# A change to a kernel

A Trainium2 kernel in raw Bass. Each change is traced through the code before it is run; then its result is given, and at the end why.

## The inputs

From the reference program:

~~~python
D_MODEL = 1024
BATCH = 1
SEQ = 512
DEPTH = 2
GLA_HEADS = 4
GLA_DK = 64
GLA_DV = 128
GLA_RANK = 16
GLA_TAU = 16.0
GLA_CHUNK = 64
DIFF_HEADS = 4
DIFF_DH = 64
DIFF_DV = 2 * DIFF_DH
Q_BLOCK = 128
REL_BUCKETS = 32
REL_MAX_DIST = 128
N_GROUPS = 4
EXPERTS_PER_GROUP = 8
N_EXPERTS = N_GROUPS * EXPERTS_PER_GROUP
TOP_K = 2
D_EXPERT = D_MODEL // 2
RMS_EPS = 1e-6
GLA_QK_W = GLA_HEADS * GLA_DK
GLA_V_W = GLA_HEADS * GLA_DV
DIFF_QK_W = DIFF_HEADS * 2 * DIFF_DH
DIFF_V_W = DIFF_HEADS * DIFF_DV
IN_SPLITS = (GLA_QK_W, GLA_QK_W, GLA_V_W, GLA_V_W, GLA_RANK, GLA_RANK,
             DIFF_QK_W, DIFF_QK_W, DIFF_V_W, D_MODEL, D_MODEL)
D_IN = GLA_QK_W * 2 + GLA_V_W * 2 + GLA_RANK * 2 + DIFF_QK_W * 2 + DIFF_V_W + D_MODEL * 2
HEAD_DIM = 64
D_MIX = D_MODEL
N_Q_HEADS = 8
N_KV_HEADS = 2
GQA_GROUP = N_Q_HEADS // N_KV_HEADS
ATTN_W = N_Q_HEADS * HEAD_DIM
KV_W = N_KV_HEADS * HEAD_DIM
N_SG_HEADS = 4
SG_W = N_SG_HEADS * HEAD_DIM
SG_CHUNK = 128
N_CONV_GROUPS = 4
def setup_inputs(seed=0):
    out = dict(first_inputs(seed))
    for name, value in second_inputs(seed + 1).items():
        if name != "x":
            out[name + "_2"] = value
    return out
def setup_inputs(seed=0):
    import zlib
    import numpy as np
    out = dict(_drawn_inputs(seed))
    spreads = {}
    factors = {'gla_b_up': 4.742,
     'gla_norm_g': 3.679,
     'diff_qnorm_g': 7.592,
     'diff_knorm_g': 8.0,
     'diff_lambda': 5.028,
     'diff_subnorm_g': 3.385,
     'b_router_group': 8.0,
     'b_router_expert': 5.876,
     'norm1_g_2': 3.873,
     'q_norm_g_2': 8.0,
     'k_norm_g_2': 8.0,
     'sg_norm_g_2': 8.0,
     'norm2_g_2': 5.01}
    for name, (base, spread) in spreads.items():
        noise = np.random.default_rng([zlib.crc32(name.encode()), seed]).standard_normal(out[name].shape)
        drawn = base * np.exp(spread * noise) if base else spread * noise
        out[name] = __import__('jax').numpy.asarray(drawn.astype(out[name].dtype))
    for name, factor in factors.items():
        out[name] = (out[name] * factor).astype(out[name].dtype)
    return out
~~~

## The kernel

This version passes the check below. Parts that the changes do not touch are left out, as marked.

~~~python
import math
from contextlib import ExitStack
import numpy as np
import concourse.bass as bass
from concourse import mybir
ALU = mybir.AluOpType
ACT = mybir.ActivationFunctionType
F32R = mybir.dt.float32r
F32 = mybir.dt.float32
I32 = mybir.dt.int32
AX_X = mybir.AxisListType.X
P = 128
D = 1024
KD = D // P
SEQ = 512
NT = SEQ // P
DEPTH = 2
# ... lines 18 to 24 left out
LAM_INIT = [0.8 - 0.6 * math.exp(-0.3 * l) for l in range(DEPTH)]
# ... lines 26 to 60 left out
class Signal:
    def __init__(self, sem, per, credit=0):
        self.sem, self.per, self.credit, self.given = sem, per, credit, 0
# ... lines 64 to 66 left out
    def at(self, step, n):
        return step * self.per + (self.credit + n)
class Tickets:
    def __init__(self, order, done, freed):
        self.index = {name: n for n, (name, *_) in enumerate(order)}
        self.order, self.done, self.freed = order, done, freed
        count, last, self.nth, self.banks, self.priors = {}, {}, {}, {}, {}
        for n, (name, who, *bank) in enumerate(order):
            count[who] = count.get(who, 0) + 1
            self.nth[name] = count[who]
            self.banks[name] = bank[0] if bank else n % 8
            self.priors[name] = last.get(self.banks[name])
            last[self.banks[name]] = name
    def bank(self, name):
        return self.banks[name]
# ... lines 82 to 85 left out
    def by(self, name):
        return self.freed[self.order[self.index[name]][1]]
# ... lines 88 to 99 left out
def order_a():
    t = [(("ada", 0), "V"), (("ada", 1), "V"), (("n1",), "V"), (("ada", 2), "V"), (("ada", 3), "V")] + [(("par",), "V"), (("adt", 0), "V"), (("nb",), "V"), (("lr",), "A"), (("gk", 0), "A")]
    t += [(("z", d, p), "V", bank) for (p, d), bank in zip(((0, 0), (0, 1), (1, 0), (1, 1)), (2, 3, 4, 7))]
# ... lines 103 to 106 left out
    def kv(p):
        return [(("kv", p, d, j), "V") for d in range(2) for j in range(4)]
    def a(p):
        return [(("a", p, hh, tt), "V") for tt in range(2) for hh in range(2)]
# ... lines 111 to 117 left out
    for i in range(len(seq) + 2):
        if i < len(seq):
            t += [(("L", i, c), "V") for c in range(2)]
        if i >= 2:
            beside = [(("T", i - 2), "A"), (branch(i), "A" if branch(i)[0] == "ga" else "V")]
# ... lines 123 to 127 left out
        if late_ada(i):
            t += [(("ada", late_ada(i)), "V")]
        if i == LAST_STEP - 1:
            t += [(("adt", 1), "V")]
    t += [(("gb", 0), "A"), (("on", HEADS - 1), "A")]
    t += [(("gb", m), "A") for m in range(1, 8)] + [(("yb", m), "V") for m in range(8)]
    for m in range(KD):
        t += [(("wo", m), "V", m % 2)]
        if m == 0:
            t += [(("sh",), "V", 6)]
        if m == 5:
            t += [(("tm", i), "A", (2, 3, 4, 7)[i]) for i in range(4)]
    t += [(("n2",), "V", 6), (("rt",), "V", 5)]
    t += [(("tm", 4 + i), "A", (0, 1, 2, 6)[i]) for i in range(4)]
    t += [(("pos",), "V", 5), (("g2",), "V", 3), (("adt", 2), "V", 4)]
    t += [(("yt", i), "V", i) for i in range(8)]
# ... lines 144 to 168 left out
def order_b():
    t = [(("par", 0), "V"), (("par", 1), "V"), (("n1",), "V"), (("kk",), "A"), (("su", 0), "V"), (("v",), "A"), (("nb", 0), "A")]
    t += [(("ss", 0), "V"), (("sw", 0), "V"), (("su", 1), "V"), (("vt",), "A")]
    t += [(("q", 0), "A"), (("rk",), "V"), (("q", 1), "A"), (("ss", 1), "V"), (("sw", 1), "V"), (("q", 2), "A"), (("ss", 2), "V"), (("sw", 2), "V")]
    t += [(("q", 3), "A"), (("ss", 3), "V"), (("sw", 3), "V"), (("k", 0), "A"), (("k", 1), "A"), (("ss", 4), "V"), (("sw", 4), "V")]
    for j in range(PAIRS + 3):
# ... lines 175 to 178 left out
        if 2 <= j < PAIRS + 2:
            t += [(("T", j - 2, 0), "A", 4), (("T", j - 2, 1), "V", 5)]
        if spread_of(j) is not None:
            t += [(("rb", spread_of(j)), "V", 6)]
        t += [(name, "A" if name[0] == "sv" else "V", 7) for name in filled(j)]
        if j in BESIDE:
            t += [(BESIDE[j], "V" if BESIDE[j][0] == "mix" else "A", 6)]
    t += [(("rb", 3), "V", 7)] + [(("wo", m), "V", m % 6) for m in range(KD)] + [(("n2",), "V", 6), (("nb", 1), "V", 7)]
    for i in range(KF):
        t += [(("ug", i), "V", (2 * i + 2) % 8), (("uv", i), "V", (2 * i + 3) % 8)]
    t += [(("dn", m), "V", (2 * KF + 2 + m) % 8) for m in range(KD)]
    return t
UPS = [(2 * n, 2) for n in range(KF // 2 - 1)] + [(KF - 2, 1), (KF - 1, 1)]
def blocks_b():
# ... lines 193 to 195 left out
    b += [(("dn", m), ("dn", m), s) for m, s in enumerate((0, 1, 2, 0, 1, 2, 1, 2))]
# ... lines 197 to 202 left out
def size_b(name):
    return {"up": lambda j: 2 * P * UPS[j][1] * KD, "dn": lambda j: KF * P}.get(name[0], lambda j: SLOT)(name[1])
# ... lines 205 to 214 left out
        before = [last for _, last, s, _ in self.blocks[:n] if s == self.slot(name)]
# ... lines 216 to 225 left out
def program(nc, ctx, inp, out):
    def sb(name, shape, dt=F32):
        return ctx.enter_context(nc.sbuf_tensor("s_" + name, shape, dt))
    def sem(name):
        return ctx.enter_context(nc.semaphore(name))
    psum = ctx.enter_context(nc.psum_tensor("psum", [P, 8, 512], F32))
    xT = sb("xT", [P, KD, SEQ])
    at = nc.sbuf_base
    hT = sb("hT", [P, KD, SEQ])
# ... lines 235 to 250 left out
    ident = sb("ident", [P, P])
# ... lines 252 to 279 left out
    lit = sb("lam_init", [P, DEPTH])
# ... lines 281 to 331 left out
    ada_rows = [[T[:, k, :] for k in range(4)] + [U[:, 8 + k, :] for k in range(4)], [hT[:, k, :] for k in range(KD)]]
# ... lines 333 to 349 left out
    hid = [hT[:, k, :] for k in range(KD)] + [slot_rows[:, k, :] for k in range(KD)] + [U[:, 16 + k, :] for k in range(6)]
# ... lines 351 to 374 left out
    def sig(name, per, credit=0):
        return Signal(sem(name), per, credit)
    TA = Tickets(ta, sig("a_tickets_done", len(ta)),
                 {"V": sig("a_freed_by_vector", counts(ta, "V"), 2 * NT - 1), "A": sig("a_freed_by_scalar", counts(ta, "A"))})
    TB = Tickets(tb, sig("b_tickets_done", len(tb), len(tb)),
                 {"V": sig("b_freed_by_vector", counts(tb, "V"), KD), "A": sig("b_freed_by_scalar", counts(tb, "A"))})
# ... lines 381 to 430 left out
    m_x_turned, m_xsT_copied = sig("m_x_turned", 1, 2), sig("m_xsT_copied", 2, 2)
    m_in_read = [sig(f"m_in_weights_read{j}", 1, 2) for j in range(2)]
    m_down_made = sig("m_down_made", 1, 2)
    m_silu_made, m_act_made = sig("m_silu", 1, 1), sig("m_act", 1, 2)
    m_act_turned, m_actT_copied = sig("m_act_turned", 1, 2), sig("m_actT", 1, 1)
    m_ys_made = sig("m_ys", 1, 2)
    m_scattered = [sem(f"m_scattered{u}") for u in range(2)]
    params_in_b = sig("b_params_in", 10 * 16, 10 * 16)
    tables_in = sig("b_tables_in", 6 * 16)
    rope_in = sig("b_rope_in", 3 * 16)
    h_high_b = sig("b_h_high", 2 * KD)
    weights_high, weights_low = sig("b_weights_high", len(SPLIT_B)), sig("b_weights_low", len(SPLIT_B))
    x_squared_b = sig("b_x_squared", 2 * KD)
    root_taken_b = sig("b_root", 8)
    inverse_made = sig("b_inverse_roots", 3)
    squares_added = sig("b_squares_added", 2)
    h_low_b = sig("b_h_low", 2 * KD)
    head_squared_b = sig("b_head_squared", 5)
    query_made = sig("b_query_made", 4)
    sv_squared = sig("b_sv_squared", NT)
    sv_mean = sig("b_sv_mean", 1)
    sv_normed = sig("b_sv_normed", NT)
    max_negated_b = sig("b_negated_max", PAIRS)
    sums_inverted = sig("b_sums_inverted", 4)
    gated, convolved = sig("b_gated", 2), sig("b_convolved", 2)
    mix_high, mix_low = sig("b_mix_high", KD), sig("b_mix_low", KD)
    up_centre, up_mixed = sig("b_up_centre", 2 * KF), sig("b_up_mixed", 2 * KF)
# ... lines 458 to 464 stand in the diff
    def high_of(n):
        return rank_high[:, 0:KD * 2 * RANK] if n == 0 else parts[:, 4 + n % 2, :]
    def slot_parts(s):
        return parts[:, s, :].rearrange("p (k n) -> p k n", k=KD)
    def slot_view(s, k, n):
        return ring[:, s, 0:k * n].rearrange("p (k n) -> p k n", k=k)
    def wview(R, name, k, n):
        return slot_view(R.slot(name), k, n)
    def flat(units):
        return units.rearrange("p a s -> p (a s)")
    def tok(t, n=1):
        return slice(t * P, (t + n) * P)
    block = ctx.enter_context(nc.Block())
    @block.sync
    def _(sp):
        def kn(w, c0, n):
            return w.rearrange("(k p) n -> p k n", p=P)[:, :, c0:c0 + n]
        for t in range(NT):
            sp.dma_start(flat(hT[:, 2 * t:2 * t + 2]), inp["x"][0, tok(t), :]).then_inc(x_in[t], 16)
        sp.wait_ge(cells_zero, 1)
        def source_a(name, l):
            kind, j = name[0], name[1] if len(name) > 1 else 0
            if kind == "ada":
                return KD, 512, kn(inp["w_ada"][l], 512 * j, 512)
            if kind == "lr":
                return KD, 32, kn(inp["w_in"][l], C_LR, 32)
            if kind in ("ya", "yb"):
# ... lines 492 to 510 left out
        with sp.Fori(0, DEPTH) as l:
# ... lines 512 to 541 left out
            sp.dma_start(hT[:], columns[1]).then_inc(ada_in[1].sem, ada_in[1].more(16))
# ... lines 543 to 560 left out
                e = sp.value_load(block_expert[0:1, bass.ds(i + (NEXP - 1), 1)], min_val=0, max_val=NEXP - 1)
                expert(l, number + (i + LASTS), e, 1, 0, False)
        total = sp.value_load(cells[0:1, 0:1], min_val=0, max_val=2 * BLOCKS)
        with sp.Fori(0, DEPTH) as l:
            for name, *_ in RB.blocks:
                s = RB.slot(name)
                if name == ("in", 0):
                    sp.wait_ge(y_loaded[NT - 1].sem, y_loaded[NT - 1].at(DEPTH, 0))
                    settle(sp)
                if name == ("in", 2):
                    sp.wait_ge(y_summed.sem, y_summed.at(DEPTH, -1))
                reader = RB.reader_before(name)
                if reader is None:
                    sp.wait_ge(freed_in_m[s % 3].sem, freed_in_m[s % 3].at(total + FIRSTS * DEPTH, s // 3 - 1))
                    settle(sp)
                    sp.wait_ge(TB.done.sem, l * TB.done.per + (TB.index[RB.reader_last(s)] + 1))
                else:
                    sp.wait_ge(TB.done.sem, TB.done_at(l, reader))
                settle(sp)
                j = name[1]
                if name[0] in ("in", "wo"):
                    src = inp["w_in_2" if name[0] == "in" else "w_out_2"][l]
                    sp.dma_start(slot_view(s, KD, 512), kn(src, 512 * j, 512)).then_inc(weights_in_b[s], 16)
                elif name[0] == "up":
                    i, n = UPS[j]
                    v = slot_view(s, KD, 2 * P * n)
                    for c in range(2):
# ... lines 588 to 597 stand in the diff
        def did(ins):
            n[0] += 1
            ins.then_inc(setup_c, 1)
            pool.wait_ge(setup_c, n[0])
        pool.dma_start(prow[0:KD, 0, :], inp["c"][0].rearrange("(k p) -> k p", p=P)).then_inc(setup_d, 16)
        pool.dma_start(flat(U[0:BUCKETS, 0:2]), inp["buckets"]).then_inc(setup_d, 16)
        pool.dma_start(U[0:BUCKETS, 2, 0:HEADS], inp["rel_bias"]).then_inc(setup_d, 16)
        pool.iota(cells[:], pattern=[[0, 2]], base=0, channel_multiplier=0).then_inc(cells_zero, 1)
        did(pool.memset(ident[:], 0.0))
        did(pool.affine_select(out=ident[:], in_=ident[:], compare_op=ALU.not_equal, fill=1.0, base=0, pattern=[[-1, P]], channel_multiplier=1))
        did(pool.memset(ones[:], 1.0))
        did(pool.memset(cact[:], 0.0))
        did(pool.memset(halves[:], 0.0))
        did(pool.memset(halves[0:64, 0:64], 1.0))
        did(pool.memset(halves[64:P, 64:P], 1.0))
        did(pool.memset(keep[:], 1.0))
        did(pool.memset(keep[:].rearrange("p (n c) -> p n c", c=CH)[:, :, 0:1], 0.0))
        did(pool.memset(tri[:], 1.0))
        did(pool.affine_select(out=tri[:], in_=tri[:], compare_op=ALU.is_gt, fill=0.0, base=0, pattern=[[1, P]], channel_multiplier=-1))
        did(pool.iota(iota_i[:], pattern=[[0, 2], [1, CAP]], base=0, channel_multiplier=0))
        did(pool.tensor_copy(iota0[:], iota_i[:]))
        did(pool.memset(wup[:], 0.0))
        did(pool.memset(aT[:], 0.0))
        for m, op, sign in ((maskf, ALU.is_ge, 1), (maskb, ALU.is_gt, -1)):
            did(pool.memset(T[:, 0, 0:P], 0.0))
            did(pool.memset(T[0:64, 0, 0:64], 1.0))
            did(pool.memset(T[64:P, 0, 64:P], 1.0))
# ... lines 625 to 641 left out
        for l0 in range(DEPTH):
# ... lines 643 to 675 left out
        for h in range(HEADS):
            pool.dma_start(rel_dram[h], flat(U[:, 8 + 2 * h:10 + 2 * h])).then_inc(m_scattered[h % 2], 16)
        with pool.Fori(0, DEPTH) as l:
# ... lines 679 to 723 left out
            load_params(DEPTH - 1 - l)
# ... lines 725 to 756 left out
        pool.wait_ge(params_in.sem, (DEPTH + 1) * params_in.per)
        for l in range(DEPTH):
            for s in (params_in_b, rope_in, tables_in, weights_low):
                s.given = 0
            if l == DEPTH - 1:
                params_in_b.given = params_in_b.per
# ... lines 763 to 774 left out
            pool.wait_ge(TB.freed["V"].sem, TB.freed["V"].at(l, 0))
# ... lines 776 to 784 left out
            for n in range(2, len(SPLIT_B)):
                low_part(n)
                if n == 2 and l < DEPTH - 1:
# ... lines 788 to 791 left out
    def _(pe):
# ... lines 793 to 804 left out
        for j in range(8):
            if j % 2 == 0:
                pe.wait_ge(x_in[j // 2], 16)
            rows = flat(hT[:, 2 * (j // 2):2 * (j // 2) + 2])
            for f in range(4):
                last = pe.transpose(psum[:, j, tok(f)], rows[:, tok(4 * (j % 2) + f)], ident[:])
# ... lines 811 to 813 left out
        pe.transpose(psum[:, 2, 0:KD], prow[0:KD, 0, :], ident[0:KD, 0:KD]).then_inc(setup_p, 1)
        pe.wait_ge(setup_v, 9)
        pe.wait_ge(setup_a, 1)
        for h in range(HEADS):
            for c in range(2):
                last = mm(psum[:, 2 * h + c, :], U[0:BUCKETS, 3, tok(h)], U[0:BUCKETS, c, :], True, True)
            last.then_inc(setup_p, 1)
        pe.wait_ge(setup_a, 1 + HEADS)
        with nc.Fori(0, DEPTH, engines=[mybir.EngineType.PE], hint_back_edge=True) as l:
            pe.wait_ge(TA.freed["V"].sem, l * TA.freed["V"].per + 1)
            def opened(name):
# ... lines 825 to 827 left out
                else:
                    pe.wait_ge(TA.freed["V"].sem, l * TA.freed["V"].per + max(TA.bank(name), 1))
                return psum[:, TA.bank(name), :]
# ... lines 831 to 861 left out
            def turn_ada(half, last):
                o = opened(("adt", half))
                pe.wait_ge(TA.by(("ada", last)).sem, TA.freed_at(l, ("ada", last)))
                done(pe.transpose(o[:, 0:P], T[:, 0, 0:P], ident[:]))
# ... lines 866 to 876 left out
            done(pe.transpose(o[:, 0:NPA], prow[0:NPA, 0, :], ident[0:NPA, 0:NPA]))
# ... lines 878 to 880 left out
            for t in range(NT):
                last = mm(o[:, tok(t)], stat[:, 8 + t:9 + t].to_broadcast([P, P]), ident[:], True, True)
# ... lines 883 to 920 left out
            def turn_kend(p):
                for d in range(2):
                    o = opened(("kt", p, d))
                    pe.wait_ge(end_keys_made.sem, end_keys_made.at(l, 2 * p + d + 1))
                    for t in range(NT):
                        last = pe.transpose(o[:, tok(t)], kend[:, d, tok(t)], ident[:])
# ... lines 927 to 1012 left out
            def turn_weights(j):
                o = opened(("T", j))
                pe.wait_ge(weights_made.sem, weights_made.at(l, j + 1))
                for k in range(NT):
                    last = pe.transpose(o[:, tok(k)], pe_[:, j % 2, 0, tok(k)], ident[:])
# ... lines 1018 to 1071 left out
            def turn_rows(half):
                for t in range(NT):
                    o = opened(("tm", 4 * half + t))
                    for f in range(4):
                        last = pe.transpose(o[:, tok(f)], xT[:, 4 * half + f, tok(t)], ident[:])
                    done(last)
            def route(k):
                pe.wait_ge(TA.by(("wo", k)).sem, TA.freed_at(l, ("wo", k)))
                for t in range(NT):
                    last = mm(logits[:, 36 * t:36 * t + 36], xT[:, k, tok(t)], router[:, k, :], k == 0 and t == 0, k == KD - 1 and t == NT - 1)
# ... lines 1082 to 1115 left out
            def last_ada(x):
                pe.wait_ge(ada_in[x].sem, ada_in[x].at(l, ada_in[x].per))
# ... lines 1118 to 1130 left out
            def indices(number, e, u):
# ... lines 1132 to 1134 left out
                for t in range(NT):
                    last = mm(psum[:, 7, 0:3], pick[u % 2][:, t, :], vals[:, t, e, :], t == 0, t == NT - 1)
                last.then_inc(m_index_made.sem, m_index_made.more())
            def turn_x(number, count, u):
                pe.wait_ge(m_gathered[u % 2], count * 16 + 16)
                pe.wait_ge(m_xsT_copied.sem, m_xsT_copied.at(number, 2 * u))
                for k in range(4):
                    last = pe.transpose(psum[:, 2, tok(k)], xs[u % 2][:, tok(k)], ident[:])
                last.then_inc(m_x_turned.sem, m_x_turned.more())
            def gate_up(made, number, count, u, prior=-1):
                for j in range(2):
# ... lines 1146 to 1150 left out
                    for k in range(4):
                        if k % 2 == 0:
                            pe.wait_ge(weights_in_m[2 * s + k // 2], count * 16 + 16)
                        for c in range(2):
                            half = slice(CAP * c, CAP * c + CAP)
                            both = w[:, k, :].rearrange("p (h f) -> p h f", h=2)[:, :, 256 * c:256 * c + 256]
                            last = mm(psum[half, u, :].rearrange("p (h f) -> p h f", h=2), xsT[u][:, k, CAP * j:CAP * j + CAP],
                                      both, j == 0 and k == 0, j == 1 and k == 3)
                    last.then_inc(m_in_read[j].sem, m_in_read[j].more())
            def down(made, count, u, prior=-1):
                pe.wait_ge(m_act_made.sem, m_act_made.at(made, u + 1))
                pe.wait_ge(m_actT_copied.sem, m_actT_copied.at(made, u))
                for k in range(2):
                    last = pe.transpose(psum[:, 4, tok(k)], act[u][:, tok(k)], ident[:])
# ... lines 1165 to 1169 left out
                for k in range(4):
                    if k % 2 == 0:
                        pe.wait_ge(weights_in_m[2 * s + k // 2], count * 16 + 16)
                    for c in range(2):
                        last = mm(psum[CAP * c:CAP * c + CAP, 5 + u, :], actT[u][:, k % 2, CAP * (k // 2):CAP * (k // 2) + CAP],
# ... lines 1175 to 1205 left out
            done(pe.transpose(o[:, 0:P], T[:, 0, 0:P], ident[:]))
            for i in range(2 * NT):
                o = opened(("yt", i))
                pe.wait_ge(y_summed.sem, y_summed.at(l, i // 2 + 1))
                for f in range(4):
                    last = pe.transpose(o[:, tok(f)], y01[i // 2][0][:, tok(4 * (i % 2) + f)], ident[:])
                done(last)
        with pe.Fori(0, DEPTH) as l:
            pe.wait_ge(TB.freed["V"].sem, TB.freed["V"].at(l, 0))
            def opened(name):
# ... lines 1216 to 1218 left out
                return psum[:, TB.bank(name), :]
            def done(last):
                last.then_inc(TB.done.sem, TB.done.more())
            def block_parts(name):
                n = SPLIT_B.index(name)
                pe.wait_ge(weights_high.sem, weights_high.at(l, n + 1))
                k = KF if name[0] == "dn" else KD
# ... lines 1226 to 1262 left out
            def spread(name, at, heads):
                o = opened(name)
                for t in range(NT):
                    for c in range(heads):
                        a, width = at + heads * t + c, P // heads
                        last = mm(o[width * c:width * c + width, tok(t)], few[:, a:a + 1].to_broadcast([P, width]), ident[:], True, True)
# ... lines 1269 to 1283 left out
            for c in range(2):
                o = opened(("par", c))
                done(pe.transpose(o[:, 0:NPB[c]], prow_b[c][0:NPB[c], :], ident[0:NPB[c], 0:NPB[c]]))
# ... lines 1287 to 1295 left out
            for t in range(NT):
                last = pe.transpose(o[:, tok(t)], v_raw[:, tok(t)], ident[:])
# ... lines 1298 to 1306 left out
            for g in range(2):
                o = opened(("k", g))
                pe.wait_ge(TB.by(("rk",)).sem, TB.freed_at(l, ("rk",)))
                for hh in range(2):
                    last = mm(o[64 * hh:64 * hh + 64, :], ident[:, 64 * g:64 * g + 64], T[:, 3, :], True, True)
# ... lines 1312 to 1338 left out
            for j in range(PAIRS + 3):
# ... lines 1340 to 1351 left out
                if 2 <= j < PAIRS + 2:
                    for c in range(2):
                        o = opened(("T", j - 2, c))
                        pe.wait_ge(TB.by(("L", j - 2, c)).sem, TB.freed_at(l, ("L", j - 2, c)))
                        for k in range(NT):
                            last = pe.transpose(o[:, tok(k)], bp[:, 2 * (j % 2) + c, tok(k)], ident[:])
# ... lines 1358 to 1360 left out
                if j in FILL:
                    name, a, b = FILL[j]
                    w = block_parts(("in", 2 if name[0] in ("sv", "cb") else 3))
                    o = opened(name) if a == 0 else psum[:, TB.bank(name), :]
# ... lines 1365 to 1377 left out
                if j in BESIDE:
                    kind = BESIDE[j][0]
                    o = opened(BESIDE[j])
                    if kind == "ws":
                        pe.wait_ge(tables_in.sem, tables_in.at(l, 6 * 16))
                        for h in range(4):
                            last = pe.transpose(o[:, tok(h)], wsr[:, h, :], ident[:])
                    elif kind == "svt":
                        x = BESIDE[j][1]
                        pe.wait_ge(TB.by(("sv", 1)).sem, TB.freed_at(l, ("sv", 1)))
                        for y in range(2):
                            for f in range(2):
                                last = pe.transpose(o[:, 256 * y + P * f:256 * y + P * f + P], sv_raw[:, f, tok(2 * x + y)], ident[:])
# ... lines 1391 to 1411 left out
                pe.wait_ge(inverse_made.sem, inverse_made.at(l, 3))
                spread(("nb", 1), 8, 1)
            for n, (i, many) in enumerate(UPS):
                w = block_parts(("up", n))
                tiles = [((kind, i + x), P * many * c + P * x) for x in range(many) for c, kind in enumerate(("ug", "uv"))]
                if i == 0:
                    names, cols = zip(*tiles[:3])
                    first_tiles(names, w, cols, 1, up_rows, (sums_of_x, spread_factor))
                    tiles = tiles[3:]
                for name, c0 in tiles:
                    fm_parts(name, w, c0, up_rows)
            hid_rows = (hid_hi, hid_lo)
            for m in range(KD):
                w = block_parts(("dn", m))
                if m == 0:
                    o = opened(("dn", 0))
                    for k in range(EARLY):
                        pe.wait_ge(hidden_low.sem, hidden_low.at(l, k + 1))
                        for b in range(2):
                            mm(o, w[0][:, k, :], hid_rows[b][k], k == 0 and b == 0, False)
                    low_of_block(w)
                    for k in range(EARLY):
                        mm(o, w[1][:, k, :], hid_rows[0][k], False, False)
                    for k in range(EARLY, KF):
                        pe.wait_ge(hidden_low.sem, hidden_low.at(l, k + 1))
                        for x, (a, b) in enumerate(TERMS):
                            last = mm(o, w[a][:, k, :], hid_rows[b][k], False, k == KF - 1 and x == 2)
# ... lines 1439 to 1448 stand in the diff
        for s in (m_take_written, m_put_written, m_act_made, m_actT_copied, y_summed):
            ve.sem_inc(s.sem, s.credit)
        for j in range(8):
            ve.wait_ge(setup_p, 1 + j)
            ve.tensor_copy(xT[:, 4 * (j % 2):4 * (j % 2) + 4, tok(j // 2)],
                           psum[:, j, :].rearrange("p (f s) -> p f s", f=4)).then_inc(setup_v, 1)
        ve.wait_ge(setup_d, 48)
        ve.tensor_copy(U[0:BUCKETS, 3, :].rearrange("p (h m) -> p h m", h=HEADS),
                       U[0:BUCKETS, 2, 0:HEADS].rearrange("p (h c) -> p h c", c=1).to_broadcast([BUCKETS, HEADS, P])).then_inc(setup_v, 1)
        ve.wait_ge(started, 1)
        ve.wait_ge(setup_p, 9 + HEADS)
        for u in range(2):
            ve.memset(xs[u], 0.0).then_inc(setup_v, 1)
        ve.wait_ge(setup_v, 11)
        ve.memset(sc[:, 39:40], 0.0).then_inc(TA.freed["V"].sem, 2 * NT - 1)
        with nc.Fori(0, DEPTH, engines=[mybir.EngineType.DVE], hint_back_edge=True) as l:
            linkA.given = 0
            def link(ins):
                ins.then_inc(linkA.sem, linkA.more())
                ve.wait_ge(linkA.sem, linkA.at(l, linkA.given))
            def done(name):
                ve.wait_ge(TA.done.sem, TA.done_at(l, name))
                return psum[:, TA.bank(name), :]
            def inverse_of_root(name):
                root = norm_roots[NORMS.index(name)]
                ve.wait_ge(TA.by(name).sem, TA.freed_at(l, name))
                link(ve.reciprocal(root, root))
                return root
            ve.memset(T[:, 3, :], 0.0)
            for t in range(NT):
                ve.wait_ge(x_squared.sem, x_squared.at(l, t + 1))
                ve.tensor_reduce(T[:, 1, tok(t)], hT[:, :, tok(t)].rearrange("p k s -> p s k"), AX_X, ALU.add).then_inc(squares_summed.sem, squares_summed.more())
# ... lines 1481 to 1506 left out
            for k in range(KD):
                ins = ve.scalar_tensor_tensor(out=hT[:, k, :], in0=xT[:, k, :], scalar=s1[:, k:k + 1], in1=o, op0=ALU.mult, op1=ALU.mult)
# ... lines 1509 to 1512 left out
            for k in range(KD):
                ve.wait_ge(h_high_a.sem, h_high_a.at(l, k + 1))
                ve.scalar_tensor_tensor(out=h_low[:, k, :], in0=hT[:, k, :], scalar=mod[:, k:k + 1], in1=h_hi[:, k, :].bitcast(F32),
# ... lines 1516 to 1680 left out
            for m in range(KD):
                ve.scalar_tensor_tensor(out=xT[:, m, :], in0=done(("wo", m)), scalar=mod[:, 16 + m:17 + m], in1=xT[:, m, :], op0=ALU.mult, op1=ALU.add).then_inc(TA.by(("wo", m)).sem, TA.by(("wo", m)).more())
# ... lines 1683 to 1742 left out
            def write_take(number, count, u):
# ... lines 1744 to 1746 left out
                ve.tensor_scalar(take_at[:, u % 2, :], psum[:, 7, 0:1], 2.0, half_row[:, 0:1], ALU.mult, ALU.add).then_inc(m_take_written.sem, m_take_written.more())
            def write_put(number, count, u):
                ve.wait_ge(m_index_made.sem, m_index_made.at(number, u + 1))
                ve.wait_ge(m_scattered[u % 2], count * 16 + 32)
                ve.tensor_scalar(put_at[:, u % 2, :], psum[:, 7, 1:2], 2.0, half_row[:, 0:1], ALU.mult, ALU.add).then_inc(m_put_written.sem, m_put_written.more())
                ve.tensor_copy(gsl[:, u % 2:u % 2 + 1], psum[:, 7, 2:3]).then_inc(m_put_written.sem, m_put_written.more())
# ... lines 1753 to 1789 left out
            def multiply(made, u, prior=-1):
                ve.wait_ge(m_silu_made.sem, m_silu_made.at(made, u + 1))
                ve.wait_ge(m_act_turned.sem, m_act_turned.at(made, u + prior))
                ve.tensor_tensor(act[u], sil[u], psum[:, u, 256:512], ALU.mult).then_inc(m_act_made.sem, m_act_made.more())
            def turned_act(made, u, prior=-1):
                ve.wait_ge(m_act_turned.sem, m_act_turned.at(made, u + 1))
                ve.wait_ge(m_down_made.sem, m_down_made.at(made, u + prior))
                ve.tensor_copy(actT[u][:, :, :], psum[:, 4, 0:256].rearrange("p (k s) -> p k s", k=2)).then_inc(m_actT_copied.sem, m_actT_copied.more())
# ... lines 1798 to 1854 left out
            for t in range(NT):
                if t < NT - 1:
                    add_rows(t + 1)
                for i in (2 * t, 2 * t + 1):
                    o = done(("yt", i))
                    for f in range(4):
                        k = 4 * (i % 2) + f
                        ins = ve.scalar_tensor_tensor(out=xT[:, k, tok(t)], in0=o[:, tok(f)], scalar=mod[:, 40 + k:41 + k], in1=xT[:, k, tok(t)], op0=ALU.mult, op1=ALU.add)
                    ins.then_inc(TA.by(("yt", i)).sem, TA.by(("yt", i)).more())
        ve.wait_ge(params_in.sem, (DEPTH + 1) * params_in.per)
        ve.wait_ge(TA.freed["V"].sem, DEPTH * TA.freed["V"].per + (2 * NT - 1))
        ve.memset(sc[:, 39:40], 0.0).then_inc(TB.freed["V"].sem, KD)
        links = [0]
        for l in range(DEPTH):
            linkB.given = 0
            for s in (TB.freed["V"], inverse_made, h_low_b, query_made, sv_mean, max_negated_b, sums_inverted, gated, convolved,
# ... lines 1871 to 1875 left out
            def done(name):
                ve.wait_ge(TB.done.sem, TB.done_at(l, name))
                return psum[:, TB.bank(name), :]
# ... lines 1879 to 1882 left out
            def low_of_rows(which, rows, gain, m):
                ve.wait_ge(h_high_b.sem, h_high_b.at(l, KD * which + m + 1))
                ve.scalar_tensor_tensor(out=rows[1][m], in0=xT[:, m, :], scalar=par[:, gain + m:gain + m + 1], in1=rows[0][m].bitcast(F32),
# ... lines 1886 to 1940 left out
            for j in range(PAIRS + 3):
                if j < PAIRS:
# ... lines 1943 to 1945 left out
                    link(ve.tensor_reduce(few[:, 152 + b:154 + b], psum[:, b:b + 2, :], AX_X, ALU.max))
# ... lines 1947 to 2004 left out
            for m in range(KD):
                ve.tensor_tensor(xT[:, m, :], done(("wo", m)), xT[:, m, :], ALU.add).then_inc(TB.by(("wo", m)).sem, TB.by(("wo", m)).more())
                if m >= 2:
                    add_square(squares_2, l, 1, m - 1)
                if m >= 1:
                    low_of_rows(1, up_rows, PB["n2"], m - 1)
            add_square(squares_2, l, 1, KD - 1)
            low_of_rows(1, up_rows, PB["n2"], KD - 1)
            inverse_of_root(1, ("n2",))
            ve.tensor_copy(token_factor, done(("nb", 1))).then_inc(TB.by(("nb", 1)).sem, TB.by(("nb", 1)).more())
            ve.wait_ge(TB.by(("nb", 1)).sem, TB.freed_at(l, ("nb", 1)))
            def low_hidden(k):
                ve.wait_ge(hidden_high.sem, hidden_high.at(l, k + 1))
                ve.tensor_tensor(hid_lo[k], hid[k], hid_hi[k].bitcast(F32), ALU.subtract).then_inc(hidden_low.sem, hidden_low.more())
            for i in range(KF):
                for c, kind in enumerate(("ug", "uv")):
                    n = 2 * i + c
                    o = product[n % 2]
                    ve.tensor_tensor(o, done((kind, i)), token_factor, ALU.mult).then_inc(TB.by((kind, i)).sem, TB.by((kind, i)).more())
                    b = n % 4
                    w = [par[:, PB[f"f{tap}"] + KF * c + i:PB[f"f{tap}"] + KF * c + i + 1] for tap in (0, 2)]
                    ve.wait_ge(up_centre.sem, up_centre.at(l, n + 1))
                    link(ve.scalar_tensor_tensor(out=up_t[:, b, 1:SEQ], in0=o[:, 0:SEQ - 1], scalar=w[0], in1=up_t[:, b, 1:SEQ], op0=ALU.mult, op1=ALU.add))
                    ve.scalar_tensor_tensor(out=up_t[:, b, 0:SEQ - 1], in0=o[:, 1:SEQ], scalar=w[1], in1=up_t[:, b, 0:SEQ - 1], op0=ALU.mult, op1=ALU.add).then_inc(up_mixed.sem, up_mixed.more())
                ve.wait_ge(up_silu.sem, up_silu.at(l, i + 1))
                ve.wait_ge(up_mixed.sem, up_mixed.at(l, 2 * i + 2))
                ve.tensor_tensor(hid[i], up_t[:, (2 * i) % 4, :], up_t[:, (2 * i + 1) % 4, :], ALU.mult).then_inc(hidden_made.sem, hidden_made.more())
                if 1 <= i <= EARLY:
                    low_hidden(i - 1)
            for k in range(EARLY, KF):
# ... lines 2035 to 2043 stand in the diff
            return ae.activation(o, i, ACT.Copy) if scale is None else ae.activation(o, i, ACT.Copy, scale=scale)
        for s in (m_silu_made, m_xsT_copied, m_ys_made):
            ae.sem_inc(s.sem, s.credit)
        ae.wait_ge(setup_p, 9)
        ae.activation(cact[:, :, 32], psum[:, 2, 0:KD], ACT.Silu).then_inc(setup_a, 1)
        for h in range(HEADS):
            ae.wait_ge(setup_p, 10 + h)
            copy(U[:, 8 + 2 * h:10 + 2 * h], psum[:, 2 * h:2 * h + 2, :]).then_inc(setup_a, 1)
        with nc.Fori(0, DEPTH, engines=[mybir.EngineType.Activation], hint_back_edge=True) as l:
            settle(ae)
            before = ae.value_load(cells[0:1, 0:1], min_val=0, max_val=2 * BLOCKS)
            def done(name):
                ae.wait_ge(TA.done.sem, TA.done_at(l, name))
                return psum[:, TA.bank(name), :]
            def squares(first, ready, rows=hT):
                for k in range(KD):
                    ready(k)
                    ae.activation(rows[:, k, :], xT[:, k, :], ACT.Square).then_inc(x_squared.sem, x_squared.more())
            def square_head(name, raw, copied=None):
                k = NORMS.index(name)
                if copied:
                    ae.wait_ge(TA.by(copied).sem, TA.freed_at(l, copied))
                if 2 <= k < 12:
                    ae.wait_ge(TA.done.sem, TA.done_at(l, NORMS[k - 2]))
                ae.activation(norm_squares[k], raw, ACT.Square).then_inc(head_squared.sem, head_squared.more())
            def take_root(name):
# ... lines 2070 to 2074 left out
            def high_part(n):
# ... lines 2076 to 2081 left out
                copy(high_of(n)[:, 0:size], ring[:, s, 0:size]).then_inc(weights_high_a.sem, weights_high_a.more())
            for t in range(NT):
                ae.wait_ge(TA.freed["V"].sem, l * TA.freed["V"].per + (2 * t + 1))
                ae.activation(hT[:, :, tok(t)], xT[:, :, tok(t)], ACT.Square).then_inc(x_squared.sem, x_squared.more())
# ... lines 2086 to 2089 left out
            for k in range(KD):
# ... lines 2091 to 2094 left out
                ae.activation(h_hi[:, k, :], hT[:, k, :], ACT.Identity, bias=mod[:, k:k + 1], scale=1.0).then_inc(h_high_a.sem, h_high_a.more())
# ... lines 2096 to 2098 left out
            copy(T[0:2 * RANK, 3, :], done(("lr",))[0:2 * RANK, :]).then_inc(TA.by(("lr",)).sem, TA.by(("lr",)).more())
            def copy_gqk(n, name):
                copy((gk + gq)[n], done(name), 0.125 if n >= 2 else None).then_inc(TA.by(name).sem, TA.by(name).more())
# ... lines 2102 to 2119 left out
            for t in range(NT):
                copy(gv[:, t, :], done(("gv", t))).then_inc(TA.by(("gv", t)).sem, TA.by(("gv", t)).more())
            def copy_kt(p):
                for d in range(2):
# ... lines 2124 to 2126 left out
                    copy(kendT[:, d, :, :], o.rearrange("p (t f) -> p t f", t=NT)).then_inc(TA.by(("kt", p, d)).sem, TA.by(("kt", p, d)).more())
            def silu_gg(i):
                ae.activation(oa[:, i, :], done(("gg", i)), ACT.Silu).then_inc(TA.by(("gg", i)).sem, TA.by(("gg", i)).more())
            def copy_o(p):
                for hh in range(2):
                    copy(raw_o[:, 2 * p + hh, :], done(("o", p, hh))).then_inc(TA.by(("o", p, hh)).sem, TA.by(("o", p, hh)).more())
            def copy_dq(i):
                copy(dq[:, i, :], done(("dq", i))).then_inc(TA.by(("dq", i)).sem, TA.by(("dq", i)).more())
# ... lines 2135 to 2155 left out
            for tile, sums in KEYS_VALUES:
# ... lines 2157 to 2160 left out
                copy((dk if kind == "dk" else dv)[:, i, :], done(tile)).then_inc(TA.by(tile).sem, TA.by(tile).more())
# ... lines 2162 to 2165 left out
            for i in range(HEADS * NT + 2):
# ... lines 2167 to 2176 left out
                if i >= 2:
                    j = i - 2
                    def copy_turned():
# ... lines 2180 to 2182 left out
                        copy(wT[:, :, tok(j % NT)], o.rearrange("p (k s) -> p k s", k=NT)).then_inc(TA.by(("T", j)).sem, TA.by(("T", j)).more())
                    if i > 2:
                        copy_turned()
                    if branch(i)[0] == "ga":
                        m = branch(i)[1]
                        copy(mrg[m], done(("ga", m))).then_inc(TA.by(("ga", m)).sem, TA.by(("ga", m)).more())
# ... lines 2189 to 2194 left out
                    if j % NT == NT - 1:
                        copy(dq[:, j // NT, :], done(("pv", j // NT))).then_inc(TA.by(("pv", j // NT)).sem, TA.by(("pv", j // NT)).more())
                if 4 <= i < 4 + HEADS:
                    ae.wait_ge(head_normed.sem, head_normed.at(l, i - 3))
                    copy(oa_hi[i - 4], oa[:, i - 4, :]).then_inc(branch_high.sem, branch_high.more())
# ... lines 2200 to 2214 left out
            for m in range(8):
# ... lines 2216 to 2220 left out
                if m < HEADS:
                    ae.wait_ge(head_normed.sem, head_normed.at(l, 13 + m))
                    copy(dq_hi[m], dq[:, m, :]).then_inc(dq_high.sem, dq_high.more())
            high_part(13)
            for m in range(8):
                ae.wait_ge(TA.by(("yb", m)).sem, TA.freed_at(l, ("yb", m)))
                copy(h_hi[:, m, :], mrg[m]).then_inc(merged_high.sem, merged_high.more())
# ... lines 2228 to 2233 left out
            for i in range(2 * NT):
# ... lines 2235 to 2238 left out
                copy(h2t[t][:, 512 * half:512 * half + 512], done(("tm", i)), stat[:, 8 + t:9 + t]).then_inc(TA.by(("tm", i)).sem, TA.by(("tm", i)).more())
            ae.wait_ge(router_diff.sem, router_diff.at(l, 2))
            ae.activation(W[:, 228:232], W[:, 228:232], ACT.Exp).then_inc(router_exp.sem, router_exp.more())
            def copy_x(made, number, u, prior=-1):
                ae.wait_ge(m_x_turned.sem, m_x_turned.at(number, u + 1))
                ae.wait_ge(m_in_read[1].sem, m_in_read[1].at(made, u + prior))
                for j in range(2):
                    for k in range(4):
                        slots, f = slice(P * k + CAP * j, P * k + CAP * j + CAP), 4 * j + k
                        ins = ae.activation(xsT[u % 2][:, k, CAP * j:CAP * j + CAP], psum[:, 2, slots], ACT.Identity,
                                            bias=mod[:, 24 + f:25 + f], scale=s1[:, 8 + f:9 + f])
                    ins.then_inc(m_xsT_copied.sem, m_xsT_copied.more())
            def silu(made, u, prior=-1):
                ae.wait_ge(m_in_read[1].sem, m_in_read[1].at(made, u + 1))
                ae.wait_ge(m_act_made.sem, m_act_made.at(made, u + prior))
                ae.activation(sil[u], psum[:, u, 0:256], ACT.Silu).then_inc(m_silu_made.sem, m_silu_made.more())
            def scale_y(made, number, count, u):
# ... lines 2256 to 2258 left out
                ae.activation(ys[u], psum[:, 5 + u, :], ACT.Copy, scale=gsl[:, u:u + 1]).then_inc(m_ys_made.sem, m_ys_made.more())
# ... lines 2260 to 2288 left out
        with ae.Fori(0, DEPTH) as l:
            def done(name):
                ae.wait_ge(TB.done.sem, TB.done_at(l, name))
                return psum[:, TB.bank(name), :]
            def take_root(freed, out, mean):
                ae.wait_ge(TB.by(freed).sem, TB.freed_at(l, freed))
                ae.activation(few[:, out:out + mean[1]], few[:, mean[0]:mean[0] + mean[1]], ACT.Sqrt).then_inc(root_taken_b.sem, root_taken_b.more())
            def high_part(n):
# ... lines 2297 to 2301 left out
                else:
                    ae.wait_ge(TB.done.sem, l * TB.done.per + (TB.index[last] + 1))
                copy(parts[:, 4 + n % 2, 0:size], ring[:, s, 0:size]).then_inc(weights_high.sem, weights_high.more())
            def take(name, place, scale=None):
                copy(place, done(name), scale).then_inc(TB.by(name).sem, TB.by(name).more())
# ... lines 2307 to 2320 left out
            for k in range(KD):
                copy(h_hi[:, k, :], xT[:, k, :], par[:, PB["n1"] + k:PB["n1"] + k + 1]).then_inc(h_high_b.sem, h_high_b.more())
            for k in range(KD):
                ae.activation(squares_1[k], xT[:, k, :], ACT.Square).then_inc(x_squared_b.sem, x_squared_b.more())
# ... lines 2325 to 2331 left out
            for t in range(NT):
                ins = copy(bv[:, t, :], o[:, tok(t)], few[:, 8 + t:9 + t])
# ... lines 2334 to 2346 left out
            for j in range(PAIRS + 3):
                if j < PAIRS:
# ... lines 2349 to 2351 left out
                    for c in range(2):
# ... lines 2353 to 2356 left out
                        ae.activation(bp[:, b + c, :], psum[:, b + c, :], ACT.Exp, bias=few[:, 156 + b + c:157 + b + c], scale=few[:, r:r + 1],
# ... lines 2358 to 2360 left out
                if 2 <= j < PAIRS + 2:
# ... lines 2362 to 2365 left out
                    copy(bwT[0][:, :, tok(t)], o.rearrange("p (k s) -> p k s", k=NT)).then_inc(TB.by(("T", j - 2, 0)).sem, TB.by(("T", j - 2, 0)).more())
# ... lines 2367 to 2384 left out
                for k in MIX_SPLIT.get(j, ()):
# ... lines 2386 to 2393 left out
                    copy(h_hi[:, k, :], mix[k]).then_inc(mix_high.sem, mix_high.more())
            for k in range(KD):
                if k == 4:
                    high_part(6)
                ae.wait_ge(TB.by(("wo", k)).sem, TB.freed_at(l, ("wo", k)))
                ae.activation(squares_2[k], xT[:, k, :], ACT.Square).then_inc(x_squared_b.sem, x_squared_b.more())
                copy(up_rows[0][k], xT[:, k, :], par[:, PB["n2"] + k:PB["n2"] + k + 1]).then_inc(h_high_b.sem, h_high_b.more())
            take_root(("n2",), 4, (0, 4))
            high_part(7)
            def high_hidden(k):
                ae.wait_ge(hidden_made.sem, hidden_made.at(l, k + 1))
                copy(hid_hi[k], hid[k]).then_inc(hidden_high.sem, hidden_high.more())
            starts = {i: n for n, (i, _) in enumerate(UPS)}
            for i in range(KF):
                if i in starts and starts[i]:
                    high_part(7 + starts[i])
                for c, kind in enumerate(("ug", "uv")):
                    n = 2 * i + c
                    ae.wait_ge(TB.by((kind, i)).sem, TB.freed_at(l, (kind, i)))
                    if i >= 2:
                        ae.wait_ge(hidden_made.sem, hidden_made.at(l, i - 1))
                    col = PB["f1"] + KF * c + i
                    ae.activation(up_t[:, n % 4, :], product[n % 2], ACT.Copy, scale=par[:, col:col + 1]).then_inc(up_centre.sem, up_centre.more())
                ae.wait_ge(up_mixed.sem, up_mixed.at(l, 2 * i + 1))
                ae.activation(up_t[:, (2 * i) % 4, :], up_t[:, (2 * i) % 4, :], ACT.Silu).then_inc(up_silu.sem, up_silu.more())
                if 1 <= i <= EARLY:
                    high_hidden(i - 1)
            for k in range(EARLY, KF):
                high_hidden(k)
                if k == 15:
# ... lines 2424 to 2429 stand in the diff
              h_scaled, root_inverse, squares_summed, z_negabs, z_log, decay_summed, decay_exp, keys_queries_decayed, end_keys_made,
              head_squared, head_normed, lambda_dots, lambda_exp, max_negated, exps_made, weights_made, router_exp,
              router_diff, selected, routed, more_blocks, y_summed, h_high_a, h_low_a, weights_high_a, weights_low_a, params_in_b,
              tables_in, rope_in, h_high_b, weights_high, weights_low, x_squared_b, root_taken_b, inverse_made, h_low_b,
              head_squared_b, query_made, sv_squared, sv_mean, sv_normed, max_negated_b, sums_inverted, gated, convolved,
              mix_high, mix_low, up_centre, up_mixed, up_silu, hidden_made, hidden_high, hidden_low):
        assert s.given == s.per, (s.sem, s.given, s.per)
_INS = ["x", "c", "w_ada", "b_ada", "norm1_g", "norm2_g", "w_in", "gla_w_up", "gla_b_up", "gla_norm_g", "diff_qnorm_g", "diff_knorm_g",
        "diff_lambda", "diff_subnorm_g", "rel_bias", "w_branch_a", "w_branch_b", "w_out", "w_router_group", "b_router_group",
        "w_router_expert", "b_router_expert", "w_expert_in", "w_expert_out", "norm1_g_2", "w_in_2", "q_norm_g_2", "k_norm_g_2",
        "sg_norm_g_2", "sg_w_2", "sg_b_2", "conv_w_2", "w_out_2", "norm2_g_2", "ffn_w_up_2", "ffn_conv_w_2", "ffn_w_down_2"]
def kernel(**inputs):
    import concourse.bacc as bacc
    from concourse.bass_utils import run_bass_kernel_spmd
    nc = bacc.Bacc("TRN2", target_bir_lowering=False, num_devices=1, dynamic_dma_scratch_size=SCRATCH)
    arrays, aps = {}, {}
    rope, swap = rope_tables()
    given = {name: np.ascontiguousarray(inputs[name]) for name in _INS}
    given.update(buckets=bucket_table(), rope=rope, swap=swap)
    for name, a in given.items():
        arrays[f"in_{name}"] = a
        aps[name] = nc.dram_tensor(f"in_{name}", a.shape, mybir.dt.from_np(a.dtype), kind="ExternalInput").ap()
    out = nc.dram_tensor("out_0", [1, SEQ, D], F32, kind="ExternalOutput").ap()
    build_kernel(nc, aps, out)
    r = run_bass_kernel_spmd(nc, [arrays], core_ids=[0])
    return r.results[0]["out_0"]
~~~

## The check

Each version is built for the chip and then run in the instruction-level simulator with its race detector on. The run must end, and the outputs must be finite and agree with the reference within bounds. A version can fail by a data race, a semaphore race, a deadlock, NaN or inf, wrong values, a read of memory that it has not written, or a refusal by the build. The simulator fills memory that was never written with NaN and refuses most reads of bytes that still belong to an earlier tile.

## Change 1, to the kernel above

~~~diff
--- before.py
+++ after.py
@@ -458,7 +458,9 @@
     up_silu = sig("b_up_silu", KF)
     hidden_made = sig("b_hidden", KF)
     hidden_high, hidden_low = sig("b_hidden_high", KF), sig("b_hidden_low", KF)
-    out_turned, out_copied, out_stored = sem("out_turned"), sem("out_copied"), sem("out_stored")
+    out_turned, out_stored = sem("out_turned"), sem("out_stored")
+    out_copied = [sem(f"out_copied_by_{n}") for n in ("vector", "scalar")]
+    out_rows = hT[:].rearrange("p (j a) (b f) -> p j (a b) f", a=2, f=2 * P)
     settled = sem("settled")
     def settle(eng):
         eng.sem_inc(settled, 1)
@@ -588,10 +590,12 @@
                         sp.dma_start(v[:, :, P * n * c:P * n * c + P * n], kn(inp["ffn_w_up_2"][l], DFF * c + P * i, P * n)).then_inc(weights_in_b[s], 16)
                 else:
                     sp.dma_start(slot_view(s, KF, P), kn(inp["ffn_w_down_2"][l], P * j, P)).then_inc(weights_in_b[s], 16)
-        for t in range(NT):
-            sp.wait_ge(out_copied, 2 * (t + 1))
-            sp.dma_start(out[0, tok(t), :], flat(hT[:, 2 * t:2 * t + 2])).then_inc(out_stored, 16)
-        sp.wait_ge(out_stored, 16 * NT)
+        for j in range(KD // 2):
+            sp.wait_ge(out_copied[0], j + 1)
+            sp.wait_ge(out_copied[1], j + 1)
+            for t in range(NT):
+                sp.dma_start(out[0, tok(t), 2 * P * j:2 * P * j + 2 * P], out_rows[:, j, t, :]).then_inc(out_stored, 16)
+        sp.wait_ge(out_stored, 16 * NT * (KD // 2))
     @block.gpsimd
     def _(pool):
         n = [0]
@@ -1439,10 +1443,10 @@
                     done(last)
                 else:
                     fm_parts(("dn", m), w, 0, hid_rows)
-        pe.wait_ge(TB.freed["V"].sem, DEPTH * TB.freed["V"].per + KD)
-        for j in range(8):
-            for f in range(4):
-                last = pe.transpose(psum[:, j, tok(f)], xT[:, 4 * (j % 2) + f, tok(j // 2)], ident[:])
+        for m in range(KD):
+            pe.wait_ge(TB.freed["V"].sem, DEPTH * TB.freed["V"].per + m + 1)
+            for t in range(NT):
+                last = pe.transpose(psum[:, TB.bank(("dn", m)), tok(t)], xT[:, m, tok(t)], ident[:])
             last.then_inc(out_turned, 1)
     @block.vector
     def _(ve):
@@ -2035,9 +2039,9 @@
                 low_hidden(k)
             for m in range(KD):
                 ve.tensor_tensor(xT[:, m, :], done(("dn", m)), xT[:, m, :], ALU.add).then_inc(TB.by(("dn", m)).sem, TB.by(("dn", m)).more())
-        for j in range(8):
-            ve.wait_ge(out_turned, j + 1)
-            ve.tensor_copy(flat(hT[:, 2 * (j // 2):2 * (j // 2) + 2])[:, 512 * (j % 2):512 * (j % 2) + 512], psum[:, j, :]).then_inc(out_copied, 1)
+        for j in range(KD // 2):
+            ve.wait_ge(out_turned, 2 * j + 1)
+            ve.tensor_copy(out_rows[:, j, :, 0:P], psum[:, TB.bank(("dn", 2 * j)), :].rearrange("p (t f) -> p t f", t=NT)).then_inc(out_copied[0], 1)
     @block.scalar
     def _(ae):
         def copy(o, i, scale=None):
@@ -2424,6 +2428,9 @@
                     high_part(19)
             for n in range(20, len(SPLIT_B)):
                 high_part(n)
+        for j in range(KD // 2):
+            ae.wait_ge(out_turned, 2 * j + 2)
+            copy(out_rows[:, j, :, P:2 * P], psum[:, TB.bank(("dn", 2 * j + 1)), :].rearrange("p (t f) -> p t f", t=NT)).then_inc(out_copied[1], 1)
     for s, who in ((linkA, "A"), (linkB, "B")):
         assert s.given == LINKS[who], (who, s.given)
     for s in (TA.done, TB.done, router_scaled, token_roots, squares_added_a, selected_ahead, branch_high, branch_low, *TA.freed.values(), *TB.freed.values(), params_in, router_bias_in, mod_ready, x_squared, root_taken,
~~~

### Trace

1. The hunks, in order.
- Semaphores: `out_copied` becomes two semaphores, so there is one more in total. A new view `out_rows` is taken over `hT`.
- SP tail: 4 groups `j`, each with two waits and four DMAs of [128, 256]. The final wait is `16 * NT * (KD // 2)`.
- PE tail: 8 rounds `m`. Each waits on `TB.freed["V"]`, transposes `xT[:, m, tok(t)]` into bank `TB.bank(("dn", m))`, and adds 1 to `out_turned`.
- Vector tail: 4 copies from the even-`m` banks into `out_rows[:, j, :, 0:P]`.
- Scalar tail: 4 copies from the odd-`m` banks into `out_rows[:, j, :, P:2 * P]`.

2. The view. `hT` is [128, 8, 512], and `"p (j a) (b f) -> p j (a b) f"` with a=2, f=256 gives j=4 and b=2. Step a is 512 elements and step b is 256, so (a b) merges into 4 steps of 256. Thus `out_rows[:, j, t, :]` is `hT[:, 2j + t//2, 256*(t%2) : +256]`. For j=0, t=3 it is plane 1, columns 256..511; for j=3, t=3 it is plane 7, columns 256..511. Nothing leaves the tensor and the groups are disjoint planes. No partition step appears after dim 0.

3. Placement of values. A transpose of `xT[:, m, tok(t)]` puts tokens on partitions and the 128 features of block m in bank columns `tok(t)`. Rearranged with `t=NT`, the bank is [128, 4, 128], matching `out_rows[:, j, :, 0:P]`, also [128, 4, 128]. For m=2j the features are 256j..256j+127; for m=2j+1 they are 256j+128..256j+255. The DMA writes `out[0, tok(t), 256j:256j+256]`. At j=2, columns 512..767 receive blocks m=4 and m=5. This agrees with the input path, where plane m of `xT` holds features 128m onward: `xT[:, 4 * (j % 2):4 * (j % 2) + 4, tok(j // 2)]`. Over all j and t, 4 x 4 pieces of 128 x 256 cover 512 x 1024.

4. Does `DEPTH * per + m + 1` mean that block m is added? The semaphore gets a credit of KD = 8 once, by `ve.memset(sc[:, 39:40], 0.0).then_inc(TB.freed["V"].sem, KD)`. It then gets `per` per layer, so its final value is 2·per + 8. The final eight vector tickets are the `dn` ones: `order_b` ends with them, and the vector code ends each layer with the add over `m`. After the add of m=0 the value is 2·per + 8 − 7 = 2·per + 1, equal to the wait for m=0. For m=4 it is 2·per + 5; for m=7 it is 2·per + 8, the old wait. Only VectorE raises it, and the Trainium skill's PSUM page calls its queue strict FIFO. The threshold names the right add, with the credit counted.

5. Bank of each round. `hid` has 8 + 8 + 6 = 22 rows, indexed by `range(KF)`, so KF = 22 fits. The dn bank is (46 + m) % 8: m=0..7 gives 6, 7, 0, 1, 2, 3, 4, 5, all distinct. Round m overwrites the bank that the add of m has just read, and step 4's wait covers that read. Meanwhile the vector may still be reading bank (46 + m + 1) % 8 or later ones, which are others. Does a transpose overwrite a bank whose product is not yet added? For m=7, bank 5 is touched only after 2·per + 8. The question closes on `pe.wait_ge(TB.freed["V"].sem, DEPTH * TB.freed["V"].per + m + 1)`.

6. PSUM collisions in the tail. Scalar can read bank 7 (m=1) after `out_turned` ≥ 2, while PE writes bank 0 (m=2) and the vector adds from bank 5 (m=7). All differ. Later the vector reads 6, 0, 2, 4 and scalar reads 7, 1, 3, 5. PE never returns to a bank in the tail. Accumulation bits do not matter, because each transpose writes its own columns and nothing accumulates afterwards.

7. Can a tail write to `hT` hit bytes still in use? `hid[0..7]` are the planes of `hT`. Their readers are the scalar copy to `hid_hi`, the vector subtract to `hid_lo`, and, if `hid_lo` or `hid_hi` lies there (those definitions are left out), the down matmuls through m=7. The tail transposes come after every dn matmul on PE, and the Trainium skill's TensorE page states that matmuls start and complete in program order. So `out_turned` ≥ 1 implies that dn 7 has finished reading.

8. The same question for the new writer, scalar, against earlier vector accesses to `hT`. It no longer starts after all vector work: at `out_turned` ≥ 2 the vector may be adding m=2..7. Those adds touch only `xT` and PSUM: `ve.tensor_tensor(xT[:, m, :], done(("dn", m)), xT[:, m, :], ALU.add)`. The vector's reads and writes of `hid` precede `hidden_low`, which PE awaits up to k=21 by `pe.wait_ge(hidden_low.sem, hidden_low.at(l, k + 1))` before finishing dn 0. The chain vector → PE → `out_turned` → scalar orders them. For the vector as writer against scalar's reads of `hid`, `low_hidden` waits for `hidden_high`. Closed both ways.

9. Low-part and weight work. Pool's split parts and SP's weight loads feed dn matmuls that precede the transposes. The tail reads only `xT` and `ident`.

10. Vector against scalar in `out_rows`. For each t, the vector writes columns 0..127 and scalar 128..255 of a 256-column piece, so no byte is shared. SP waits for both semaphores to reach j+1 before reading group j. While its DMAs run, the writers work on planes 2(j+1) and beyond.

11. Counts. `out_turned` goes 1..8 from PE alone, in order. The vector waits for 1, 3, 5, 7 and scalar for 2, 4, 6, 8. Each `out_copied` has one engine and reaches 4. `out_stored` receives 16 DMAs of 16, which is 256, and the wait is 16·4·4 = 256. No intermediate value of it is awaited, so the DMA page's warning about DMAs sharing a semaphore does not apply: only the full sum is used.

12. Deadlock. PE's tail waits on vector adds, which wait on `TB.done` increments issued before the tail. Vector and scalar tails wait only on PE, and SP waits on both. PE waits on neither copy. Scalar's last `high_part` calls precede its tail and are needed by dn matmuls that come earlier. No cycle.

13. Legality. ScalarE reads fp32 PSUM and writes fp32 SBUF with 3-D patterns of 128-column runs. `copy` is defined at the top of the scalar block, so it is in scope after the loop, and called without a scale it uses plain `ACT.Copy`. The DMA has 1 KiB runs over 128 rows, far below the descriptor limit. The one extra semaphore fits unless the 256 on the core, of which some are reserved, are already taken; that total cannot be formed from the printed lines. The final assertions list only Signals and do not include `out_copied`.

14. Weighing. No fault was met. The riskiest new access is scalar's write into `hT` while vector adds are still running; it is ordered through `hidden_low` and PE's in-order `out_turned`. The early transpose is closed by the threshold checked in step 4. What remains is hidden placement or the semaphore total, both small. The forecast is a pass.

Verdict before the run: it passes the check (chance of passing: 91 in 100).

### Result

The version passed the check. It also gave the right result on a Trainium2 chip.

## Why change 1 passed

A near version failed with a data race:

~~~text
PsumBankConflict: PSUM bank conflict (core 0): PE WRITE(psum) and the earlier DVE READ(psum) both use PSUM bank 0, partitions 0-31, and nothing orders them: the earlier instruction is DVE instruction #2114 and engine PE is only synchronized with DVE instructions through #2112.
Prior Instruction I-12987 : DVE TensorTensor wait:S[b_tickets_done]>=514 out=[dt.float32@s_xT_set+1024:[[4096, 128], [1, 512]]] in=[dt.float32@psum_set:[[4096, 128], [1, 512]], dt.float32@s_xT_set+1024:[[4096, 128], [1, 512]]] op=AluOpType.add  update:S[b_freed_by_vector]++1
[cut]
~~~

From that version to this one:

~~~diff
--- before.py
+++ after.py
@@ -1447,5 +1447,5 @@
             pe.wait_ge(TB.freed["V"].sem, DEPTH * TB.freed["V"].per + m + 1)
             for t in range(NT):
-                last = pe.transpose(psum[:, m, tok(t)], xT[:, m, tok(t)], ident[:])
+                last = pe.transpose(psum[:, TB.bank(("dn", m)), tok(t)], xT[:, m, tok(t)], ident[:])
             last.then_inc(out_turned, 1)
     @block.vector
@@ -2042,5 +2042,5 @@
         for j in range(KD // 2):
             ve.wait_ge(out_turned, 2 * j + 1)
-            ve.tensor_copy(out_rows[:, j, :, 0:P], psum[:, 2 * j, :].rearrange("p (t f) -> p t f", t=NT)).then_inc(out_copied[0], 1)
+            ve.tensor_copy(out_rows[:, j, :, 0:P], psum[:, TB.bank(("dn", 2 * j)), :].rearrange("p (t f) -> p t f", t=NT)).then_inc(out_copied[0], 1)
     @block.scalar
     def _(ae):
@@ -2431,5 +2431,5 @@
         for j in range(KD // 2):
             ae.wait_ge(out_turned, 2 * j + 2)
-            copy(out_rows[:, j, :, P:2 * P], psum[:, 2 * j + 1, :].rearrange("p (t f) -> p t f", t=NT)).then_inc(out_copied[1], 1)
+            copy(out_rows[:, j, :, P:2 * P], psum[:, TB.bank(("dn", 2 * j + 1)), :].rearrange("p (t f) -> p t f", t=NT)).then_inc(out_copied[1], 1)
     for s, who in ((linkA, "A"), (linkB, "B")):
         assert s.given == LINKS[who], (who, s.given)
~~~

The weak point is the early start. The old PE tail waited for all eight `dn` adds; the new one starts round m after add m alone, while later adds still read PSUM. The transpose must therefore go into a bank whose last reader is already counted.

`t += [(("dn", m), "V", (2 * KF + 2 + m) % 8) for m in range(KD)]` with KF = 22 gives banks 6, 7, 0, 1, 2, 3, 4, 5. `psum[:, TB.bank(("dn", m)), tok(t)]` reuses exactly the bank that add m has read, and the wait `DEPTH * TB.freed["V"].per + m + 1` counts that add.

The near version wrote `psum[:, m, tok(t)]`. Round 0 wrote bank 0, which the add of m=2 reads. The message shows this: the DVE add has output offset 1024 = 2 x 512, so it is block 2. It is instruction #2114, and PE is synchronized only through #2112, which is add 0 if the adds are consecutive. By the same arithmetic, rounds 0 to 5 each used the bank of add m+2; only round 0's clash is shown by the run.

The deciding rule, from the message and the Trainium skill's PSUM page, is that two engines must be ordered on a bank and quadrant, whatever the address. The passing kernel before the change was protected by its wait for `+ KD`.

The trace in hindsight. The forecast was right. Step 5 decided it, resting on step 4's count: it derived banks 6, 7, 0, 1, 2, 3, 4, 5 and matched each round to its own add. Recounted: final value 2·per + 8, wait 2·per + 1 for m=0, 256 for `out_stored`; all hold. Step 14 called the scalar write into `hT` the riskiest access; the near version's run shows the bank choice was at least as exposed, and step 5 had closed it. Step 7 could not place `hid_lo` and `hid_hi`, whose definitions are left out, though its argument covers either place; step 13 rested on an unseen semaphore total. The simulator pass settles both for the build and race detector; the chip run shows a right result there.

To carry over. When one wait for all readers of PSUM is split into a wait per round, derive from the allocation table which bank each round writes, and check that the wait counts that bank's last reader.
